# A change to a kernel

A Trainium2 kernel in Tile for eight cores. Each change is traced through the code before it is run; then its result is given, and at the end why.

## The inputs

From the reference program:

~~~python
D_MODEL = 1024
BATCH = 1
SEQ = 256
DEPTH = 1
DEC_BATCH = 1
DEC_SEQ = 256
PAST_LEN = 128
GRID_W = 64
NA_HEADS = 16
NA_HEAD_DIM = 64
NA_WIDTH = NA_HEADS * NA_HEAD_DIM
WIN_R = 8
WIN_C = 16
QCB = WIN_C
KCB = 2 * WIN_C
NCB = GRID_W // QCB
SSD_EXPAND = 2
D_INNER = SSD_EXPAND * D_MODEL
SSD_HEAD_DIM = 64
SSD_HEADS = D_INNER // SSD_HEAD_DIM
SSD_GROUPS = 8
SSD_STATE = 128
SSD_CONV = 5
SSD_CHUNK = 128
CONV_CH = D_INNER + 2 * SSD_GROUPS * SSD_STATE
MEM_TOKENS = 256
MEM_HEADS = 4
MEM_HEAD_DIM = 256
MEM_WIDTH = MEM_HEADS * MEM_HEAD_DIM
N_BRANCH = 3
D_FF = 2816
IN_SIZES = (NA_WIDTH, NA_WIDTH, NA_WIDTH, MEM_WIDTH, D_INNER, CONV_CH, 2 * SSD_HEADS, N_BRANCH * D_MODEL)
IN_WIDTH = 3 * NA_WIDTH + MEM_WIDTH + D_INNER + CONV_CH + 2 * SSD_HEADS + N_BRANCH * D_MODEL
RMS_EPS = 1e-6
NEG_INF = -1e30
kernel_name = 'hybrid_na_ssd_memory_encoder'
_first_inputs = setup_float32
_narrow_inputs = setup_float32
~~~

The reference program's inputs, by name, type and shape, before any split over the cores:

~~~text
x_prompt: bfloat16 [1, 256, 1024]
x_sample: bfloat16 [1, 256, 1024]
mem_prompt: bfloat16 [1, 256, 1024]
mem_sample: bfloat16 [1, 256, 1024]
ffn1_norm: bfloat16 [1, 1024]
ffn1_w_gate: bfloat16 [1, 1024, 2816]
ffn1_w_up: bfloat16 [1, 1024, 2816]
ffn1_w_down: bfloat16 [1, 2816, 1024]
mix_norm: bfloat16 [1, 1024]
w_in: bfloat16 [1, 1024, 13376]
na_q_norm: bfloat16 [1, 64]
na_k_norm: bfloat16 [1, 64]
na_rpb: bfloat16 [1, 16, 15, 31]
conv_w: bfloat16 [1, 5, 4096]
conv_b: bfloat16 [1, 4096]
dt_bias_f: bfloat16 [1, 32]
dt_bias_b: bfloat16 [1, 32]
a_log_f: bfloat16 [1, 32]
a_log_b: bfloat16 [1, 32]
ssd_d: bfloat16 [1, 32]
ssd_norm: bfloat16 [1, 2048]
mem_norm: bfloat16 [1, 1024]
w_mem_kv: bfloat16 [1, 1024, 2048]
mem_q_norm: bfloat16 [1, 256]
mem_k_norm: bfloat16 [1, 256]
w_br_na: bfloat16 [1, 1024, 1024]
w_br_ssd: bfloat16 [1, 2048, 1024]
w_br_mem: bfloat16 [1, 1024, 1024]
w_out: bfloat16 [1, 1024, 1024]
ffn2_norm: bfloat16 [1, 1024]
ffn2_w_gate: bfloat16 [1, 1024, 2816]
ffn2_w_up: bfloat16 [1, 1024, 2816]
ffn2_w_down: bfloat16 [1, 2816, 1024]
~~~

## The kernel

This version passes the check below. Parts that the changes do not touch are left out, as marked.

~~~python
import numpy as np
import concourse.bass as bass
import concourse.tile as tile
from concourse import mybir
BF = mybir.dt.bfloat16
F32 = mybir.dt.float32
F32R = mybir.dt.float32r
I32 = mybir.dt.int32
AF = mybir.ActivationFunctionType
ALU = mybir.AluOpType
AX = mybir.AxisListType
ALL = ("core_a", "core_b", "hbm")
G8 = [list(range(8))]
EPS = 1e-6
O_Q, O_K, O_V, O_QM, O_Z, O_XS, O_B, O_C, O_DT, O_G = (
    0, 1024, 2048, 3072, 4096, 6144, 8192, 9216, 10240, 10304)
MJ = (128, 128, 96)
def input_shard_spec():
    col = (None, None, ALL)
    return {
        "ffn1_w_gate": col, "ffn1_w_up": col, "ffn1_w_down": col,
        "ffn2_w_gate": col, "ffn2_w_up": col, "ffn2_w_down": col,
        "w_br_na": col, "w_br_ssd": col, "w_br_mem": col, "w_out": col,
        "mix_norm": (None, ALL), "ffn2_norm": (None, ALL), "ssd_norm": (None, ALL),
        "dt_bias_f": (None, ALL), "dt_bias_b": (None, ALL),
        "a_log_f": (None, ALL), "a_log_b": (None, ALL), "ssd_d": (None, ALL),
        "na_rpb": (None, ALL, None, None),
    }
def host_constants():
# ... lines 30 to 38 left out
    na = np.tile(na, (2, 4))
    flip = np.kron(np.eye(2), np.eye(64)[::-1]).astype(np.float32)
    return np.concatenate([ident, tri_f, one, tri_b, na, flip], 1).astype(mybir.dt.np(BF))
def kernel(tc: tile.TileContext, ins: dict, outs: list) -> None:
    nc = tc.nc
    V, S, PE, Q, GP = nc.vector, nc.scalar, nc.tensor, nc.sync, nc.gpsimd
# ... lines 45 to 49 left out
    with ExitStack() as es:
# ... lines 51 to 54 left out
        def W(shape, name, dt=BF):
            return wp.tile(shape, dt, name=name)
        def A(shape, name, dt=BF):
            return ap.tile(shape, dt, name=name)
        def T(s, shape, name, dt=BF, bufs=2, tag=None):
            tag = f"{tag or name}_{s}"
            return tp.tile(shape, dt, name=f"{name}_{s}", tag=tag, bufs=bufs)
        def K1(s, shape, name, dt=F32):
            return T(s, shape, name, dt, 4, "k1")
        def K2(s, shape, name, dt=F32):
            return T(s, shape, name, dt, 2, "k2")
        def KH(s, shape, name, dt=BF):
            return T(s, shape, name, dt, 4, "kh")
        def P(s, shape, name, dt=F32):
            return pm.tile(shape, dt, name=f"p_{name}{s}", tag=f"p{s}")
        with tc.block(name='main', schedule_with_timeline_sim=True):
            with ExitStack() as es2:
# ... lines 72 to 74 left out
                def after(d, other, why):
                    tc.add_manual_dep(d.ins, other.ins.name,
                                      mybir.DependencyInfo(mybir.DependencyClass.Sync, mybir.DependencyReason.DATA),
                                      reason=why)
                def ld(out, in_):
                    d = Q.dma_start(out=out, in_=in_)
                    if len(hist) >= 3:
                        after(d, hist[-3], "bounded load queue")
                    hist.append(d)
                    return d
                pending = []
                def later(out, in_):
                    pending.append((out, in_))
                def release(n, trigger=None):
                    for _ in range(min(n, len(pending))):
                        d = ld(*pending.pop(0))
                        if trigger is not None:
                            after(d, trigger, "exchange first")
                def bcast_row(row, n, parts=128):
                    return bass.AP(tensor=row.tensor, offset=row.offset, ap=[[0, parts], [1, n]])
# ... lines 95 to 99 left out
                def load_tok(src, s):
                    t = ap.tile([128, 2, 1024], BF, name=f"xt{s}", tag=f"xt{s}")
                    ld(t[:], src[0].rearrange("(a p) d -> p a d", p=128))
                    return t
                wg, wu, wd = [None, None], [None, None], [None, None]
                def bcast_row(row, n, parts=128):
                    return bass.AP(tensor=row.tensor, offset=row.offset, ap=[[0, parts], [1, n]])
# ... lines 107 to 111 left out
                def load_tok(src, s):
                    t = ap.tile([128, 2, 1024], BF, name=f"xt{s}", tag=f"xt{s}")
                    ld(t[:], src[0].rearrange("(a p) d -> p a d", p=128))
                    return t
                wg, wu, wd = [None, None], [None, None], [None, None]
                def load_gu(i, put=ld):
                    n = f"ffn{i + 1}_w_"
                    t = wp.tile([128, 6144], BF, name="wgu", tag="wgu")
                    wg[i] = t[:, 0:2816].rearrange("p (a f) -> p a f", a=8)
                    wu[i] = t[:, 2816:5632].rearrange("p (a f) -> p a f", a=8)
                    put(wg[i], ins[n + "gate"][0].rearrange("(a p) f -> p a f", p=128))
                    put(wu[i], ins[n + "up"][0].rearrange("(a p) f -> p a f", p=128))
                def load_d(i, put=ld):
                    wd[i] = wp.tile([128, 8, 3, 128], BF, name="wd", tag="wd")
                    w = ins[f"ffn{i + 1}_w_down"][0].rearrange("(r q) c -> q r c", r=8)
                    put(wd[i][:, :, 0:2, :], w[0:256].rearrange("(p j) r c -> p r j c", j=2))
                    put(wd[i][0:96, :, 2, :], w[256:352])
# ... lines 129 to 133 left out
                D = GP
# ... lines 135 to 159 left out
                for e in range(2):
                    D.dma_start(out=Dcol[64 * e:64 * e + 64, :],
                                in_=bass.AP(tensor=dsrc.tensor, offset=dsrc.offset + e, ap=[[0, 64], [2, 2]]))
                load_gu(0)
                xt[1] = load_tok(x_ins[1], 1)
                load_d(0)
                cst = T(1, [128, 768], "cst", BF, 1, "zs")
                ld(cst[:], consts[:, 128:896])
                xo = T(0, [128, 4, 128], "xo", BF, 1, "s_x1")
# ... lines 169 to 175 left out
                wdt = T(0, [128, 8, 64], "wdt", BF, 1, "s_x0")
                later(wch[:, :, 512:640], win[:, :, bass.ds(pid * 128 + O_B, 128)])
                later(wch[:, :, 640:768], win[:, :, bass.ds(pid * 128 + O_C, 128)])
                later(wch[:, :, 256:512], win[:, :, bass.ds(pid * 256 + O_XS, 256)])
                later(wdt[:], win[:, :, O_DT:O_DT + 64])
                for i, o in enumerate((O_Q, O_K, O_V)):
                    later(wtok[:, :, i * 128:(i + 1) * 128], win[:, :, bass.ds(pid * 128 + o, 128)])
                rpbt = T(0, [64, 2, 448], "rpbt", BF, 1, "zs")
                rsrc = ins["na_rpb"][0]
                for h in range(2):
                    Q.dma_start(out=rpbt[:, h, :].rearrange("p (r c) -> p r c", r=7),
                                in_=bass.AP(tensor=rsrc.tensor, offset=rsrc.offset + h * 465 + 4 * 31 - 48,
                                            ap=[[1, 64], [31, 7], [1, 64]]))
                later(wch[:, :, 0:256], win[:, :, bass.ds(pid * 256 + O_Z, 256)])
                memt = wp.tile([128, 6144], BF, name="memt", tag="wgu")
                mt = memt[:, 0:4096].rearrange("p (s a d) -> p s a d", s=2, a=2)
                um = memt[:, 4096:6144].rearrange("p (k t) -> p k t", k=8)
                for s in range(2):
                    later(mt[:, s], m_ins[s][0].rearrange("(a p) d -> p a d", p=128))
                wkv = wp.tile([128, 8, 512], BF, name="wkv", tag="wkv")
                wkv_in = ins["w_mem_kv"][0].rearrange("(a p) f -> p a f", p=128)
                later(wkv[:, :, 0:256], wkv_in[:, :, bass.ds(head * 256, 256)])
                later(wkv[:, :, 256:512], wkv_in[:, :, bass.ds(head * 256 + 1024, 256)])
                later(wqm[:], win[:, :, bass.ds(head * 256 + O_QM, 256)])
                for b in range(3):
                    later(wch[:, :, (6 + b) * 128:(7 + b) * 128], win[:, :, bass.ds(pid * 128 + O_G + 1024 * b, 128)])
                onec = W([128, 1], "onec")
                V.memset(onec[:], 1.0)
# ... lines 204 to 214 left out
                def gain_cols(i):
                    gps = P(0, [128, 16], "g", BF)
                    PE.transpose(gps[:, 0:8], nrow[0:8, :], idb[0:8, 0:8]) if i == 0 else \
                        PE.transpose(gps[:], nrow[:], idb[0:16, 0:16])
                    V.tensor_copy(gcol[:, 8 * i:8 * i + 8], gps[:, 8 * i:8 * i + 8])
# ... lines 220 to 223 left out
                def rsqrt(s, v, n, tag):
                    y = T(s, [128, n], "rs_y" + tag, F32)
                    a = T(s, [128, n], "rs_a" + tag, F32)
                    yi = y[:].bitcast(I32)
                    V.tensor_scalar(yi, v.bitcast(I32), 1, None, op0=ALU.logical_shift_right)
                    V.tensor_scalar(yi, yi, -1, 1597463007, op0=ALU.mult, op1=ALU.add)
                    for _ in range(2):
                        V.scalar_tensor_tensor(a[:], y[:], -0.5, y[:], op0=ALU.mult, op1=ALU.mult)
                        V.tensor_tensor(a[:], a[:], v, op=ALU.mult)
                        V.scalar_tensor_tensor(y[:], a[:], 1.5, y[:], op0=ALU.add, op1=ALU.mult)
                    return y
                def bcast_tok(s, r, name):
                    dgt = K1(s, [128, 2, 128], "diag", F32R)
                    for t in range(2):
                        V.tensor_scalar(dgt[:, t, :], idf, r[:, t:t + 1], None, op0=ALU.mult)
                    ps = P(s, [128, 256], name)
                    PE.matmul(ps[:], onef[:], dgt[:].rearrange("p t c -> p (t c)"), start=True, stop=True)
                    return ps
                def row_scale(s, v, tag):
                    r = rsqrt(s, v, 2, tag)
                    ps = bcast_tok(s, r, "rb")
                    rB = T(s, [128, 256], "rB", F32, 1)
                    S.copy(rB[:], ps[:])
                    return r, rB
                def both(x):
                    return x.unsqueeze(1).to_broadcast([x.shape[0], 2, 256])
                def gain_transpose(s, src, g0, dst):
                    for q in range(4):
                        ps = P(s, [128, 2, 256], "xT", BF)
                        for c in range(2):
                            for t in range(2):
                                k = 2 * q + c
                                PE.transpose(ps[:, c, 128 * t:128 * t + 128], src(t)[:, 128 * k:128 * k + 128], idb[:])
                        S.mul(dst[:, 2 * q, :], ps[:, 0, :], gcol[:, g0 + 2 * q:g0 + 2 * q + 1])
                        vi = V.tensor_scalar(dst[:, 2 * q + 1, :], ps[:, 1, :], gcol[:, g0 + 2 * q + 1:g0 + 2 * q + 2], None,
                                             op0=ALU.mult)
                    return vi.ins
                def token_var(s, src):
                    ssq = T(s, [128, 2], "n_ssq", F32)
                    j0 = K2(s, [128, 1024], "sqa", BF)
                    S.activation(j0[:], src(0), AF.Square, accum_out=ssq[:, 0:1])
                    j1 = K2(s, [128, 1024], "sqb", BF)
                    V.tensor_tensor_reduce(out=j1[:], in0=src(1), in1=src(1), scale=1.0, scalar=0.0,
                                           op0=ALU.mult, op1=ALU.add, accum_out=ssq[:, 1:2])
                    v = T(s, [128, 2], "n_v", F32)
                    V.tensor_scalar(v[:], ssq[:], 1.0 / 1024, EPS, op0=ALU.mult, op1=ALU.add)
                    return v
                RA = [A([128, 6144], f"RA{s}") for s in range(2)]
                OMt = A([128, 4096], "OMt")
                RBt = A([128, 2, 2080], "RBt")
                RB = [RBt[:, s, :] for s in range(2)]
                H = [RA[s][:, 0:6144].rearrange("p (r j f) -> p r j f", r=8, j=3) for s in range(2)]
                ON = [RA[s][:, 0:2048].rearrange("p (r f) -> p r f", r=8) for s in range(2)]
                OS = [RA[s][:, 2048:6144].rearrange("p (r j f) -> p r j f", r=8, j=2) for s in range(2)]
                OM = OMt[:].rearrange("p (r j f) -> p r j f", r=8, j=2)
                XR = [RB[s].rearrange("p (r f) -> p r f", r=8) for s in range(2)]
                XD = RBt[:].rearrange("p s (r f) -> p s r f", r=8)
                XE = [A([128, 2048], f"XE{s}") for s in range(2)]
                MR = [XE[s][:].rearrange("p (r f) -> p r f", r=8) for s in range(2)]
                OUTB = [RB[s][:, 0:2048].rearrange("p (r t f) -> p r t f", r=8, t=2) for s in range(2)]
                shared = [t[:] for t in RA + [RBt, OMt] + XE]
                cc = es2.enter_context(tc.collective(replica_groups=G8, shared_outs=shared, sems=26))
                semi = iter(cc.sems)
                def bcast(dst, src, pat="R p f -> S p R f", loads=0):
                    sem = next(semi)
                    inc = cc.remote_dma_broadcast_einops(dst, src, remote_sem=sem, repeat=pat)
                    trigger = cc.last_trigger
                    cc.wait_inc(sem, inc, acquire=[dst])
                    release(loads, trigger)
                xres = [A([128, 256], f"xres{s}", F32) for s in range(2)]
                def split_scaled(hi, lo, src, g):
                    S.mul(hi, src, g)
                    V.scalar_tensor_tensor(lo, src, g, hi, op0=ALU.mult, op1=ALU.subtract)
                def residual(s):
                    ps = P(s, [128, 256], "xo", BF)
                    for t in range(2):
                        PE.transpose(ps[:, 128 * t:128 * t + 128], xo[:, 2 * s + t, :], idb[:])
                    S.copy(xres[s][:], ps[:])
                def ffn_up(i, s, X, rB, loads=(0, 0, 0), mid=None):
                    hs = ap.tile([128, 3, 256], BF, name=f"hs{s}", tag=f"hs{s}")
                    for j in range(3):
                        m = MJ[j]
                        csl = slice(j, 256, 2) if j < 2 else slice(256, 352)
                        ps = P(s, [128, 2, 256], "up")
                        for q, w in enumerate((wg[i], wu[i])):
                            for k in range(8):
                                mi = PE.matmul(ps[0:m, q, :], w[:, k, csl], X[:, k, 0:256], start=k == 0, stop=k == 7)
                        if j == 0:
                            rB = rB()
                        gr = K2(s, [128, 2, 256], "f_gr")
                        V.tensor_tensor(gr[0:m], ps[0:m], both(rB[0:m]), op=ALU.mult)
                        th = KH(s, [128, 256], "f_th")
                        ai = S.activation(th[0:m], gr[0:m, 0, :], AF.Tanh, scale=0.5)
                        t2 = K1(s, [128, 256], "f_t2")
                        V.scalar_tensor_tensor(t2[0:m], th[0:m], 1.0, gr[0:m, 0, :], op0=ALU.add, op1=ALU.mult)
                        vi = V.tensor_tensor(hs[0:m, j, :], t2[0:m], gr[0:m, 1, :], op=ALU.mult)
                        bcast(H[s][0:m, :, j, :], hs[0:m, j, :], loads=loads[j])
                        if mid is not None and j == 1:
                            mid()
                        if j == 0:
                            first = mi.ins, ai.ins, vi.ins
                    return first, (mi.ins, ai.ins, vi.ins)
                def send_x(i, s, xf, g, loads=0):
                    xs_ = A([128, 260], f"xsend{i}{s}")
                    ai = S.mul(xs_[:, 0:256], xf[:], g)
                    sq = KH(s, [128, 256], "x_sq")
                    V.tensor_tensor(sq[:], xf[:], xf[:], op=ALU.mult)
                    ps = P(s, [128, 2], "xss")
                    for t in range(2):
                        PE.matmul(ps[:, t:t + 1], sq[:, 128 * t:128 * t + 128], onec[:], start=True, stop=True)
                    vi = V.tensor_copy(xs_[:, 256:260].bitcast(F32), ps[:])
                    bcast(XR[s].bitcast(I32), xs_[:].bitcast(I32), loads=loads)
                    return vi.ins, ai.ins
                def recv_norm(i, s):
                    X = XR[s]
                    v = T(s, [128, 2], "rn_v", F32)
                    V.tensor_reduce(v[:], X[:, :, 256:260].bitcast(F32).rearrange("p r t -> p t r"), op=ALU.add, axis=AX.X)
                    V.tensor_scalar(v[:], v[:], 1.0 / 1024, EPS, op0=ALU.mult, op1=ALU.add)
                    r, rB = row_scale(s, v[:], "x")
                    ev = evs[:, s, :]
                    if i == 0:
                        V.tensor_scalar(ev, v[:], EPS, None, op0=ALU.mult)
                    return X, r, rB, ev
                def ffn1_down(s):
                    ps = P(s, [128, 256], "dn")
                    n = 0
                    for j in range(3):
                        for r in range(8):
                            PE.matmul(ps[:], wd[0][0:MJ[j], r, j, :], H[s][0:MJ[j], r, j, :], start=n == 0, stop=n == 23)
                            n += 1
                    x1 = xres[s]
                    V.scalar_tensor_tensor(x1[:], ps[:], 0.25, xres[s][:], op0=ALU.mult, op1=ALU.add)
                    return x1
                evs = A([128, 2, 2], "evs", F32)
                kTm = A([128, 2, 2, 256], "kTm")
                vm = A([128, 2, 256], "vm")
                def mem_kv(s):
                    def src(t):
                        return mt[:, bass.ds(half, 1), t, :].rearrange("p o d -> p (o d)")
                    gain_transpose(s, src, 8, um)
                    v = token_var(s, src)
                    rm = rsqrt(s, v[:], 2, "n")
                    ev = T(s, [128, 2], "mk_ev", F32)
                    V.tensor_scalar(ev[:], v[:], EPS, None, op0=ALU.mult)
                    kn = K2(s, [128, 2, 256], "kn", F32)
                    ssq = T(s, [128, 2], "mk_s", F32)
                    pss = []
                    for t in range(2):
                        ps = P(s, [128, 512], "kv")
                        for k in range(8):
                            PE.matmul(ps[:], um[:, k, 128 * t:128 * t + 128], wkv[:, k, :], start=k == 0, stop=k == 7)
                        S.mul(vm[:, t, :], ps[:, 256:512], rm[:, t:t + 1])
                        junk = KH(s, [128, 256], "mk_j")
                        S.activation(junk[:], ps[:, 0:256], AF.Square, accum_out=ssq[:, t:t + 1])
                        pss.append(ps)
                    V.scalar_tensor_tensor(ssq[:], ssq[:], 1.0 / 256, ev[:], op0=ALU.mult, op1=ALU.add)
                    r = rsqrt(s, ssq[:], 2, "mk")
                    for t in range(2):
                        V.tensor_scalar(kn[:, t, :], pss[t][:, 0:256], r[:, t:t + 1], None, op0=ALU.mult)
                    pst = P(s, [128, 2, 256], "kT")
                    for t in range(2):
                        for j in range(2):
                            PE.transpose(pst[:, j, 128 * t:128 * t + 128], kn[:, t, 128 * j:128 * j + 128], idf)
                    for j in range(2):
                        split_scaled(kTm[:, j, 0, :], kTm[:, j, 1, :], pst[:, j, :], cols[:, 32 + j:33 + j])
                def load_branch():
                    wo = W([128, 8, 128], "wo")
                    wbr = wp.tile([128, 32, 128], BF, name="wkv", tag="wkv")
                    wbn, wbs = wbr[:, 0:8, :], wbr[:, 8:24, :]
                    wbm = wbr[:, 24:32, :].rearrange("p (h j) c -> p h j c", j=2)
                    later(wbn, ins["w_br_na"][0].rearrange("(k p) c -> p k c", p=128))
                    later(wbs, ins["w_br_ssd"][0].rearrange("(k p) c -> p k c", p=128))
                    later(wbm, ins["w_br_mem"][0].rearrange("(h p j) c -> p h j c", p=128, j=2))
                    later(wo[:], ins["w_out"][0].rearrange("(k p) c -> p k c", p=128))
                    return wo, wbn, wbs, wbm
                def mem_attn(s):
                    ps = P(s, [128, 2, 256], "mq")
                    for t in range(2):
                        for k in range(8):
                            PE.matmul(ps[:, t, :],
                                      XD[:, bass.ds(half, 1), k, 128 * t:128 * t + 128].rearrange("p o c -> p (o c)"),
                                      wqm[:, k, :], start=k == 0, stop=k == 7)
                    ssq = T(s, [128, 2], "mk_s", F32)
                    for t in range(2):
                        junk = KH(s, [128, 256], "mk_j")
                        S.activation(junk[:], ps[:, t, :], AF.Square, accum_out=ssq[:, t:t + 1])
                    eh = evs[:, bass.ds(half, 1), :].rearrange("p o c -> p (o c)")
                    V.scalar_tensor_tensor(ssq[:], ssq[:], 1.0 / 256, eh, op0=ALU.mult, op1=ALU.add)
                    r = rsqrt(s, ssq[:], 2, "mk")
                    qn = K2(s, [128, 2, 256], "m_qn")
                    for t in range(2):
                        V.tensor_scalar(qn[:, t, :], ps[:, t, :], r[:, t:t + 1], None, op0=ALU.mult)
                    pst = P(s, [128, 2, 256], "mqT")
                    for j in range(2):
                        for t in range(2):
                            PE.transpose(pst[:, j, 128 * t:128 * t + 128], qn[:, t, 128 * j:128 * j + 128], idf)
                    qT = K2(s, [128, 2, 2, 256], "mq_T", BF)
                    for j in range(2):
                        split_scaled(qT[:, j, 0, :], qT[:, j, 1, :], pst[:, j, :], gsc[:, 3 + j:4 + j])
                    ss = P(s, [128, 2, 256], "ms")
                    mx = T(s, [128, 2], "m_mx", F32)
                    l = T(s, [128, 2], "m_l", F32)
                    p = K1(s, [128, 2, 256], "m_p", BF)
                    for t in range(2):
                        n = 0
                        for a, b in ((0, 0), (1, 0), (0, 1)):
                            for j in range(2):
                                PE.matmul(ss[:, t, :], qT[:, j, a, 128 * t:128 * t + 128], kTm[:, j, b, :],
                                          start=n == 0, stop=n == 5)
                                n += 1
                    V.tensor_reduce(mx[:], ss[:], op=ALU.max, axis=AX.X, negate=True)
                    for t in range(2):
                        S.activation(p[:, t, :], ss[:, t, :], AF.Exp, bias=mx[:, t:t + 1], accum_out=l[:, t:t + 1])
                    V.reciprocal(l[:], l[:])
                    for t in range(2):
                        V.tensor_scalar(p[:, t, :], p[:, t, :], l[:, t:t + 1], None, op0=ALU.mult)
                    ppt = P(s, [128, 2, 256], "mpT", BF)
                    for t in range(2):
                        for u in range(2):
                            PE.transpose(ppt[:, u, 128 * t:128 * t + 128], p[:, t, 128 * u:128 * u + 128], idb[:])
                    pT = K1(s, [128, 2, 256], "m_pT", BF)
                    S.copy(pT[:], ppt[:])
                    po = P(s, [128, 2, 256], "mo")
                    for j in range(2):
                        for u in range(2):
                            PE.matmul(po[:, j, :], vm[:, u, j:256:2], pT[:, u, :], start=u == 0, stop=u == 1)
                    om = A([128, 2, 256], "om")
                    S.copy(om[:], po[:])
                    bcast(OM, om[:], "R p j f -> S p R j f")
                def tok_proj(s, X, rt, ev):
                    qkT = A([128, 2, 256], f"qkT{s}")
                    vt = A([128, 2, 128], f"vt{s}")
                    dtx = A([128, 2, 8], f"dtx{s}", F32)
                    ssq = T(s, [128, 2, 4], "qk_s", F32)
                    pss = []
                    for t in range(2):
                        ps = P(s, [128, 392], "tok")
                        for k in range(8):
                            PE.matmul(ps[:], X[:, k, 128 * t:128 * t + 128], wtok[:, k, :], start=k == 0, stop=k == 7)
                        V.scalar_tensor_tensor(dtx[:, t, :], ps[:, 384:392], rt[:, t:t + 1], dtbf[:], op0=ALU.mult, op1=ALU.add)
                        sq = K1(s, [128, 256], "qk_sq")
                        S.activation(sq[:], ps[:, 0:256], AF.Square)
                        S.mul(vt[:, t, :], ps[:, 256:384], rt[:, t:t + 1])
                        V.tensor_reduce(ssq[:, t, :], sq[:].rearrange("p (g c) -> p g c", g=4), op=ALU.add, axis=AX.X)
                        V.tensor_scalar(ssq[:, t, :], ssq[:, t, :], 1.0 / 64, ev[:, t:t + 1], op0=ALU.mult, op1=ALU.add)
                        pss.append(ps)
                    r = rsqrt(s, ssq[:].rearrange("p t g -> p (t g)"), 8, "qk")
                    qkn = K2(s, [128, 2, 256], "qkn", F32)
                    for t in range(2):
                        V.tensor_tensor(qkn[:, t, :].rearrange("p (g c) -> p g c", g=4),
                                        pss[t][:, 0:256].rearrange("p (g c) -> p g c", g=4),
                                        r[:, 4 * t:4 * t + 4].unsqueeze(2).to_broadcast([128, 4, 64]), op=ALU.mult)
                    pst = P(s, [128, 2, 256], "qkT")
                    for t in range(2):
                        for i in range(2):
                            PE.transpose(pst[:, i, 128 * t:128 * t + 128], qkn[:, t, 128 * i:128 * i + 128], idf)
                    S.mul(qkT[:, 0, :], pst[:, 0, :], gsc[:, 2:3])
                    S.mul(qkT[:, 1, :], pst[:, 1, :], gk_na)
                    return qkT, vt, dtx
                def na_attn(s, qkT, vt):
                    mx = T(s, [128, 4], "na_mx", F32)
                    nm = T(s, [128, 4], "na_nm", F32)
                    l = T(s, [128, 4], "na_l", F32)
                    ph = []
                    for h in range(2):
                        ps = P(s, [128, 2, 256], "nas")
                        hp = slice(64 * h, 64 * h + 64)
                        for qt in range(2):
                            PE.matmul(ps[:, qt, :], qkT[hp, 0, 128 * qt:128 * qt + 128], qkT[hp, 1, :], start=True, stop=True)
                        sc = K2(s, [128, 2, 256], "na_s", F32)
                        p = T(s, [128, 2, 256], "na_p")
                        for qt in range(2):
                            i = 2 * h + qt
                            V.tensor_tensor_reduce(out=sc[:, qt, :], in0=ps[:, qt, :], in1=nab[:, i, :], scale=1.0,
                                                   scalar=-1e30, op0=ALU.add, op1=ALU.max, accum_out=mx[:, i:i + 1])
                        V.tensor_scalar(nm[:, 2 * h:2 * h + 2], mx[:, 2 * h:2 * h + 2], -1.0, None, op0=ALU.mult)
                        for qt in range(2):
                            i = 2 * h + qt
                            S.activation(p[:, qt, :], sc[:, qt, :], AF.Exp, bias=nm[:, i:i + 1], accum_out=l[:, i:i + 1])
                        V.reciprocal(l[:, 2 * h:2 * h + 2], l[:, 2 * h:2 * h + 2])
                        for qt in range(2):
                            i = 2 * h + qt
                            V.tensor_scalar(p[:, qt, :], p[:, qt, :], l[:, i:i + 1], None, op0=ALU.mult)
                        ph.append(p)
                    po = P(s, [128, 256], "nao")
                    for h in range(2):
                        pst = P(s, [128, 2, 256], "npT", BF)
                        for kt in range(2):
                            for qt in range(2):
                                PE.transpose(pst[:, kt, 128 * qt:128 * qt + 128],
                                             ph[h][:, qt, 128 * kt:128 * kt + 128], idb[:])
                        pT = K1(s, [128, 2, 256], "na_pT", BF)
                        S.copy(pT[:], pst[:])
                        for kt in range(2):
                            PE.matmul(po[64 * h:64 * h + 64, :], vt[:, kt, 64 * h:64 * h + 64], pT[:, kt, :],
                                      start=kt == 0, stop=kt == 1)
                    on = A([128, 256], f"on{s}")
                    S.copy(on[:], po[:])
                    bcast(ON[s], on[:], loads=4 if s == 0 else 0)
                def ch_proj(s, X, c, out):
                    for k in range(8):
                        PE.matmul(out, wch[:, k, 128 * c:128 * c + 128], X[:, k, 0:256], start=k == 0, stop=k == 7)
                def conv_in(s, X, nrm):
                    xr = ap.tile([128, 4, 516], BF, name=f"xt{s}", tag=f"xt{s}")
                    raw, xc = xr[:, :, 0:260], xr[:, :, 260:516]
                    V.memset(raw[:, :, 0:2], 0.0)
                    V.memset(raw[:, :, 258:260], 0.0)
                    for c0 in (2, 0):
                        ps = P(s, [128, 2, 256], "cin")
                        for c in range(2):
                            ch_proj(s, X, 2 + c0 + c, ps[:, c, :])
                        if c0 == 2:
                            nrm = nrm()
                            rB = nrm[2]
                        V.tensor_tensor(raw[:, c0:c0 + 2, 2:258], ps[:], both(rB[:]), op=ALU.mult)
                        pc = P(s, [128, 2, 256], "conv")
                        for c in range(2):
                            for t in range(5):
                                PE.matmul(pc[:, c, :], dg[:, (c0 + c) * 5 + t, :], raw[:, c0 + c, t:t + 256],
                                          start=t == 0, stop=t == 4)
                        for c in range(2):
                            bcol = cwh[:, 20 + c0 + c:21 + c0 + c]
                            th = KH(s, [128, 256], "c_th")
                            S.activation(th[:], pc[:, c, :], AF.Tanh, bias=bcol)
                            y = K1(s, [128, 256], "c_y")
                            S.activation(y[:], pc[:, c, :], AF.Identity, bias=bcol)
                            V.scalar_tensor_tensor(xc[:, c0 + c, :], th[:], 1.0, y[:], op0=ALU.add, op1=ALU.mult)
                    return xc, nrm
                def ssd_dt(s, dtx):
                    z = T(s, [128, 2, 8], "s_z", F32, 1)
                    S.activation(z[:], dtx[:], AF.Abs)
                    S.activation(z[:], z[:], AF.Exp, scale=-1.0)
                    y = T(s, [128, 2, 8], "s_y", F32, 1)
                    w = T(s, [128, 2, 8], "s_w", F32, 1)
                    e = T(s, [128, 2, 8], "s_e", F32, 1)
                    V.scalar_tensor_tensor(y[:], z[:], -0.3069, z[:], op0=ALU.mult, op1=ALU.mult)
                    V.tensor_tensor(y[:], y[:], z[:], op=ALU.add)
                    V.tensor_scalar(w[:], z[:], 1.0, None, op0=ALU.add)
                    for _ in range(2):
                        S.activation(e[:], y[:], AF.Exp, scale=-1.0)
                        V.tensor_tensor(e[:], e[:], w[:], op=ALU.mult)
                        V.scalar_tensor_tensor(y[:], e[:], -1.0, y[:], op0=ALU.add, op1=ALU.add)
                    dt_ = T(s, [128, 2, 8], "s_dt", F32, 1)
                    V.scalar_tensor_tensor(dt_[:], dtx[:], 0.0, y[:], op0=ALU.max, op1=ALU.add)
                    dA = T(s, [128, 2, 8], "s_dA", F32, 1)
                    V.tensor_tensor(dA[:], dt_[:], nea[:].unsqueeze(1).to_broadcast([128, 2, 8]), op=ALU.mult)
                    dAr_ = T(s, [128, 2, 8], "s_dAr", F32R, 1)
                    V.tensor_copy(dAr_[:], dA[:])
                    return dt_, dA, dAr_[:].unsqueeze(3).to_broadcast([128, 2, 8, 128])
                def ssd_decay(s, dA, dAr):
                    E = [XE[s][:, 0:1536].rearrange("p (h c) -> p h c", h=4), T(s, [128, 4, 384], "s_E1", BF, 1)[:]]
                    for j2 in range(2):
                        sgs = []
                        for d in range(2):
                            sg = K2(s, [128, 2, 2, 128], "s_sg", F32R)
                            V.tensor_tensor(sg[:], strict[:, d, :].unsqueeze(1).unsqueeze(1).to_broadcast([128, 2, 2, 128]),
                                            dA[:, :, 4 * d + 2 * j2:4 * d + 2 * j2 + 2].unsqueeze(3).to_broadcast([128, 2, 2, 128]),
                                            op=ALU.mult)
                            sgs.append(sg)
                        for i in range(2):
                            j = 2 * j2 + i
                            sg = sgs[0]
                            pf = P(s, [128, 384], "sf")
                            PE.matmul(pf[:, 0:256], sg[:, 0, i, :], cumf, start=True, stop=False)
                            PE.matmul(pf[:, 128:256], dAr[:, 1, j, :], cumf[:, 0:128], start=False, stop=True)
                            PE.matmul(pf[:, 256:384], sg[:, 1, i, :], cumf[:, 0:128], start=True, stop=True)
                            S.activation(E[0][:, j, :], pf[:], AF.Exp)
                        for i in range(2):
                            j = 2 * j2 + i
                            h = 4 + j
                            sg = sgs[1]
                            pb = P(s, [128, 384], "sb")
                            PE.matmul(pb[:, 128:384], sg[:, 1, i, :], cumb, start=True, stop=False)
                            PE.matmul(pb[:, 128:256], dAr[:, 0, h, :], cumb[:, 128:256], start=False, stop=True)
                            PE.matmul(pb[:, 0:128], sg[:, 0, i, :], cumb[:, 128:256], start=True, stop=True)
                            S.activation(E[1][:, j, :], pb[:], AF.Exp)
                    return E
                def z_gate(s, X, rB):
                    pz = P(s, [128, 2, 256], "z")
                    for j in range(2):
                        ch_proj(s, X, j, pz[:, j, :])
                    gz = K2(s, [128, 2, 256], "gz")
                    V.tensor_tensor(gz[:], pz[:], both(rB[:]), op=ALU.mult)
                    th = T(s, [128, 2, 256], "z_th", BF, 1)
                    S.activation(th[:], gz[:], AF.Tanh, scale=0.5)
                    zs = T(s, [128, 2, 256], "zs", F32, 1)
                    V.scalar_tensor_tensor(zs[:], th[:], 1.0, gz[:], op0=ALU.add, op1=ALU.mult)
                    return zs
                def ssd(s, xc, dt_, E, zs):
                    pcb = P(s, [128, 2, 256], "cb")
                    for st in range(2):
                        PE.matmul(pcb[:, st, :], xc[:, 2, 128 * st:128 * st + 128], xc[:, 3, :], start=True, stop=True)
                    cbF = T(s, [128, 384], "s_cbF", BF, 1)
                    cbB = T(s, [128, 384], "s_cbB", BF, 1)
                    V.tensor_tensor(cbF[:, 0:256], pcb[:, 0, :], mf[:, 0:256], op=ALU.mult)
                    V.tensor_tensor(cbF[:, 256:384], pcb[:, 1, 128:256], mf[:, 256:384], op=ALU.mult)
                    V.tensor_tensor(cbB[:, 0:128], pcb[:, 0, 0:128], mb[:, 0:128], op=ALU.mult)
                    V.tensor_tensor(cbB[:, 128:384], pcb[:, 1, :], mb[:, 128:384], op=ALU.mult)
                    pxt = P(s, [128, 2, 256], "xk", BF)
                    for j in range(2):
                        for t in range(2):
                            PE.transpose(pxt[:, t, 128 * j:128 * j + 128], xc[:, j, 128 * t:128 * t + 128], idb[:])
                    xd = [T(s, [128, 2, 256], f"s_x{d}", BF, 1) for d in range(2)]
                    for d in range(2):
                        V.tensor_tensor(xd[d][:].rearrange("p t (h c) -> p t h c", h=4),
                                        pxt[:].rearrange("p t (h c) -> p t h c", h=4),
                                        dt_[:, :, 4 * d:4 * d + 4].unsqueeze(3).to_broadcast([128, 2, 4, 64]), op=ALU.mult)
                    yz = T(s, [128, 2, 256], "s_yz", BF, 1)
                    sq = T(s, [128, 2, 256], "s_sq", BF, 1)
                    for j in range(2):
                        for d, c in enumerate((cbF, cbB)):
                            V.tensor_tensor(E[d][:, 2 * j:2 * j + 2, :], E[d][:, 2 * j:2 * j + 2, :],
                                            c[:].unsqueeze(1).to_broadcast([128, 2, 384]), op=ALU.mult)
                        p = P(s, [128, 256], "sy")
                        for i in range(2):
                            h = 2 * j + i
                            o = p[64 * i:64 * i + 64, :]
                            hc = slice(64 * h, 64 * h + 64)
                            PE.matmul(o, xd[0][:, 0, hc], E[0][:, h, 0:256], start=True, stop=False)
                            PE.matmul(o, xd[1][:, 1, hc], E[1][:, h, 128:384], start=False, stop=False)
                            PE.matmul(o[:, 128:256], xd[0][:, 1, hc], E[0][:, h, 256:384], start=False, stop=False)
                            PE.matmul(o[:, 0:128], xd[1][:, 0, hc], E[1][:, h, 0:128], start=False, stop=True)
                        yd = K1(s, [128, 256], "s_yd")
                        V.scalar_tensor_tensor(yd[:], xc[:, j, :], Dcf[:, j:j + 1], p[:], op0=ALU.mult, op1=ALU.add)
                        V.tensor_tensor(yz[:, j, :], yd[:], zs[:, j, :], op=ALU.mult)
                        S.activation(sq[:, j, :], yz[:, j, :], AF.Square)
                    pss = P(s, [128, 2], "sss")
                    for t in range(2):
                        for j in range(2):
                            PE.matmul(pss[:, t:t + 1], sq[:, j, 128 * t:128 * t + 128], onec[:], start=j == 0, stop=j == 1)
                    v = T(s, [128, 2], "s_v", F32)
                    V.tensor_scalar(v[:], pss[:], 0.25 / 256, EPS, op0=ALU.mult, op1=ALU.add)
                    r = rsqrt(s, v[:], 2, "s")
                    rb = bcast_tok(s, r, "sr")
                    os_ = A([128, 2, 256], f"os{s}")
                    for j in range(2):
                        V.scalar_tensor_tensor(os_[:, j, :], yz[:, j, :], gsc[:, j:j + 1], rb[:], op0=ALU.mult, op1=ALU.mult)
                    bcast(OS[s], os_[:], "R p j f -> S p R j f", loads=4 if s else 0)
                def gates(s, X, rB):
                    gt = ap.tile([128, 3, 256], BF, name=f"gt{s}", tag=f"hs{s}")
                    for b in range(3):
                        ps = P(s, [128, 256], "gt")
                        ch_proj(s, X, 6 + b, ps[:])
                        gg = K1(s, [128, 256], "gg")
                        V.tensor_tensor(gg[:], ps[:], rB[:], op=ALU.mult)
                        S.activation(gt[:, b, :], gg[:], AF.Tanh, scale=0.5)
                    return gt
                def merge(s, gt, x1):
                    wo, wbn, wbs, wbm = wbranch
                    pn = P(s, [128, 256], "bn")
                    for r in range(8):
                        PE.matmul(pn[:], wbn[:, r, :], ON[s][:, r, :], start=r == 0, stop=r == 7)
                    ta = K1(s, [128, 256], "g_a")
                    V.scalar_tensor_tensor(ta[:], gt[:, 0, :], 1.0, pn[:], op0=ALU.add, op1=ALU.mult)
                    pme = P(s, [128, 256], "bm")
                    n = 0
                    for h in range(4):
                        for j in range(2):
                            PE.matmul(pme[:], wbm[:, h, j, :], OM[:, 2 * h + s, j, :], start=n == 0, stop=n == 7)
                            n += 1
                    tb = K1(s, [128, 256], "g_b")
                    V.scalar_tensor_tensor(tb[:], gt[:, 2, :], 1.0, pme[:], op0=ALU.add, op1=ALU.mult)
                    V.tensor_tensor(ta[:], ta[:], tb[:], op=ALU.add)
                    psd = P(s, [128, 256], "bs")
                    for k in range(16):
                        PE.matmul(psd[:], wbs[:, k, :], OS[s][:, k // 2, k % 2, :], start=k == 0, stop=k == 15)
                    tc_ = K1(s, [128, 256], "g_c")
                    V.scalar_tensor_tensor(tc_[:], gt[:, 1, :], 1.0, psd[:], op0=ALU.add, op1=ALU.mult)
                    mg = A([128, 256], f"mg{s}")
                    V.tensor_tensor(mg[:], ta[:], tc_[:], op=ALU.add)
                    bcast(MR[s], mg[:])
                def out_proj(s, x1):
                    wo = wbranch[0]
                    po = P(s, [128, 256], "wo")
                    for r in range(8):
                        PE.matmul(po[:], wo[:, r, :], MR[s][:, r, :], start=r == 0, stop=r == 7)
                    V.scalar_tensor_tensor(x1[:], po[:], 0.5, x1[:], op0=ALU.mult, op1=ALU.add)
                    return x1
                def x2_tok(s, x2):
                    ps = P(s, [128, 2, 128], "x2t")
                    for t in range(2):
                        PE.transpose(ps[:, t, :], x2[:, 128 * t:128 * t + 128], idf)
                    xk = A([128, 2, 128], f"x2t{s}", F32)
                    S.copy(xk[:], ps[:])
                    return xk
                def ffn2_down(s, x2t):
                    ob = A([128, 2, 128], f"ob{s}")
                    ps = P(s, [128, 2, 128], "dn2")
                    for t in range(2):
                        n = 0
                        for j in range(3):
                            for r in range(8):
                                PE.matmul(ps[:, t, :], H[s][0:MJ[j], r, j, 128 * t:128 * t + 128], wd[1][0:MJ[j], r, j, :],
                                          start=n == 0, stop=n == 23)
                                n += 1
                    V.scalar_tensor_tensor(ob[:], ps[:], 0.25, x2t[:], op0=ALU.mult, op1=ALU.add)
                    bcast(OUTB[s], ob[:], "R p j f -> S p R j f")
                    for t in range(2):
                        Q.dma_start(out=outs[s][0][128 * t:128 * t + 128, :].rearrange("p (r c) -> p r c", r=8),
                                    in_=OUTB[s][:, :, t, :])
                x1 = [None, None]
                sx = []
                def down_a():
                    x1[0] = ffn1_down(0)
                    sx.append(send_x(0, 0, x1[0], gcs[0], loads=2))
                gcs = []
                release(1)
                for s in range(2):
                    u0 = MR[s]
                    xsrc = lambda t, s=s: xt[s][:, t, :]
                    xe = gain_transpose(s, xsrc, 0, u0)
                    v = token_var(s, xsrc)
                    if s == 1:
                        with tc.issue_after(last[0]), tc.issue_after(xe):
# ... lines 738 to 749 left out
                            gcs.append(gmix)
                    first, last = ffn_up(0, s, u0, lambda s=s, v=v: row_scale(s, v[:], "n")[1], loads=(1, 1, 2) if s == 0 else (1, 1, 1),
                                         mid=down_a if s else None)
                with tc.issue_after(first[0]), tc.issue_after(first[1]), tc.issue_after(first[2]):
                    gain_cols(1)
# ... lines 755 to 776 left out
                with tc.issue_after(last[0]), tc.issue_after(sx[0][1]), tc.issue_after(sx[0][0]):
                    residual(1)
                    dg = W([128, 20, 128], "dg")
                    for ch in range(4):
                        for t in range(5):
                            col = (t * 2 + ch) if ch < 2 else (10 + 5 * (ch - 2) + t)
                            if ch < 2:
                                S.mul(dg[:, ch * 5 + t, :], idb[:], cwh[:, col:col + 1])
                            else:
                                V.tensor_scalar(dg[:, ch * 5 + t, :], idb[:], cwh[:, col:col + 1], None, op0=ALU.mult)
                    V.tensor_copy(wtok[:, :, 384:388], wdt[:, :, bass.ds(pid * 4, 4)])
                    V.tensor_copy(wtok[:, :, 388:392], wdt[:, :, bass.ds(pid * 4 + 32, 4)])
                    dtbf = W([128, 8], "dtbf", F32)
                    V.tensor_copy(dtbf[:], dtb[:])
                    nea = W([128, 8], "nea", F32)
                    S.activation(nea[:], alg[:], AF.Exp)
                    V.tensor_scalar(nea[:], nea[:], -1.0, None, op0=ALU.mult)
                    Dcf = W([128, 2], "Dcf", F32)
                    V.tensor_copy(Dcf[:], Dcol[:])
                x1[1] = ffn1_down(1)
                send_x(0, 1, x1[1], gmix, loads=2)
                release(4)
                wbranch = load_branch()
                gts = [None, None]
                st = [None, None]
                for s in range(2):
                    X = XR[s]
                    xc, (_, rt, rB, ev) = conv_in(s, X, lambda s=s: recv_norm(0, s))
                    qkT, vt, dtx = tok_proj(s, X, rt, ev)
                    dt_, dA, dAr = ssd_dt(s, dtx)
                    E = ssd_decay(s, dA, dAr)
                    zs = z_gate(s, X, rB)
                    na_attn(s, qkT, vt)
                    if s:
                        mem_kv(s)
                        mem_attn(s)
                        load_gu(1, later)
                        load_d(1, later)
                    ssd(s, xc, dt_, E, zs)
                    gts[s] = gates(s, X, rB)
                x2t = [None, None]
                for s in range(2):
                    merge(s, gts[s], x1[s])
                for s in range(2):
                    x2 = out_proj(s, x1[s])
                    send_x(1, s, x2, gf2)
                    x2t[s] = x2_tok(s, x2)
                for s in range(2):
                    ffn_up(1, s, XR[s], lambda s=s: recv_norm(1, s)[2])
                for s in range(2):
                    ffn2_down(s, x2t[s])
~~~

## The check

Each version is built for the chip and then run in the instruction-level simulator with its race detector on. The run must end, and the outputs must be finite and agree with the reference within bounds. A version can fail by a data race, a semaphore race, a deadlock, NaN or inf, wrong values, a read of memory that it has not written, or a refusal by the build. The simulator fills memory that was never written with NaN and refuses most reads of bytes that still belong to an earlier tile. Tile gives a tile its slot at its first write; tiles of one tag take their slots in the order in which the code first writes them, while other ready work may be reordered; a deadlock over slots is found when the kernel is built. The race detector takes semaphore waits and drains, with what follows from them, as order. Queue order serves between TensorE's matmuls and transposes, except in the row-tile case below; on another engine it does not order a compute instruction's write after an earlier compute instruction's read, whatever the distance. It also counts as data races, when nothing orders them, two engines on one PSUM bank and 32-partition quadrant, reads included; two matmuls from different row tiles of one tiling mode into one bank and quadrant; and two Pool instructions in which different Q7 cores both read or both write the same 16 partitions, the cores being counted from each operand's start partition. A wait on an engine's compute instruction covers its earlier compute instructions. Most reads of SBUF or PSUM bytes last written under another tensor's name are refused, padding included.

## Change 1, to the kernel above

~~~diff
--- before.py
+++ after.py
@@ -396,7 +396,7 @@
                     later(wbm, ins["w_br_mem"][0].rearrange("(h p j) c -> p h j c", p=128, j=2))
                     later(wo[:], ins["w_out"][0].rearrange("(k p) c -> p k c", p=128))
                     return wo, wbn, wbs, wbm
-                def mem_attn(s):
+                def mem_attn(s, loads):
                     ps = P(s, [128, 2, 256], "mq")
                     for t in range(2):
                         for k in range(8):
@@ -449,7 +449,7 @@
                             PE.matmul(po[:, j, :], vm[:, u, j:256:2], pT[:, u, :], start=u == 0, stop=u == 1)
                     om = A([128, 2, 256], "om")
                     S.copy(om[:], po[:])
-                    bcast(OM, om[:], "R p j f -> S p R j f")
+                    bcast(OM, om[:], "R p j f -> S p R j f", loads=loads)
                 def tok_proj(s, X, rt, ev):
                     qkT = A([128, 2, 256], f"qkT{s}")
                     vt = A([128, 2, 128], f"vt{s}")
@@ -480,7 +480,7 @@
                     S.mul(qkT[:, 0, :], pst[:, 0, :], gsc[:, 2:3])
                     S.mul(qkT[:, 1, :], pst[:, 1, :], gk_na)
                     return qkT, vt, dtx
-                def na_attn(s, qkT, vt):
+                def na_attn(s, qkT, vt, loads):
                     mx = T(s, [128, 4], "na_mx", F32)
                     nm = T(s, [128, 4], "na_nm", F32)
                     l = T(s, [128, 4], "na_l", F32)
@@ -519,7 +519,7 @@
                                       start=kt == 0, stop=kt == 1)
                     on = A([128, 256], f"on{s}")
                     S.copy(on[:], po[:])
-                    bcast(ON[s], on[:], loads=4 if s == 0 else 0)
+                    bcast(ON[s], on[:], loads=loads)
                 def ch_proj(s, X, c, out):
                     for k in range(8):
                         PE.matmul(out, wch[:, k, 128 * c:128 * c + 128], X[:, k, 0:256], start=k == 0, stop=k == 7)
@@ -609,7 +609,7 @@
                     zs = T(s, [128, 2, 256], "zs", F32, 1)
                     V.scalar_tensor_tensor(zs[:], th[:], 1.0, gz[:], op0=ALU.add, op1=ALU.mult)
                     return zs
-                def ssd(s, xc, dt_, E, zs):
+                def ssd(s, xc, dt_, E, zs, loads):
                     pcb = P(s, [128, 2, 256], "cb")
                     for st in range(2):
                         PE.matmul(pcb[:, st, :], xc[:, 2, 128 * st:128 * st + 128], xc[:, 3, :], start=True, stop=True)
@@ -658,7 +658,7 @@
                     os_ = A([128, 2, 256], f"os{s}")
                     for j in range(2):
                         V.scalar_tensor_tensor(os_[:, j, :], yz[:, j, :], gsc[:, j:j + 1], rb[:], op0=ALU.mult, op1=ALU.mult)
-                    bcast(OS[s], os_[:], "R p j f -> S p R j f", loads=4 if s else 0)
+                    bcast(OS[s], os_[:], "R p j f -> S p R j f", loads=loads)
                 def gates(s, X, rB):
                     gt = ap.tile([128, 3, 256], BF, name=f"gt{s}", tag=f"hs{s}")
                     for b in range(3):
@@ -797,31 +797,46 @@
                 send_x(0, 1, x1[1], gmix, loads=2)
                 release(4)
                 wbranch = load_branch()
-                gts = [None, None]
-                st = [None, None]
-                for s in range(2):
+                st = [{}, {}]
+                def front(s):
+                    d = st[s]
                     X = XR[s]
-                    xc, (_, rt, rB, ev) = conv_in(s, X, lambda s=s: recv_norm(0, s))
+                    xc, (_, rt, rB, ev) = conv_in(s, X, lambda: recv_norm(0, s))
                     qkT, vt, dtx = tok_proj(s, X, rt, ev)
-                    dt_, dA, dAr = ssd_dt(s, dtx)
-                    E = ssd_decay(s, dA, dAr)
-                    zs = z_gate(s, X, rB)
-                    na_attn(s, qkT, vt)
-                    if s:
-                        mem_kv(s)
-                        mem_attn(s)
-                        load_gu(1, later)
-                        load_d(1, later)
-                    ssd(s, xc, dt_, E, zs)
-                    gts[s] = gates(s, X, rB)
-                x2t = [None, None]
-                for s in range(2):
-                    merge(s, gts[s], x1[s])
-                for s in range(2):
+                    d.update(X=X, xc=xc, rB=rB, qkT=qkT, vt=vt)
+                    d["dt"], d["dA"], dAr = ssd_dt(s, dtx)
+                    d["E"] = ssd_decay(s, d["dA"], dAr)
+                def z_part(s):
+                    st[s]["zs"] = z_gate(s, st[s]["X"], st[s]["rB"])
+                def na_part(s, loads=0):
+                    na_attn(s, st[s]["qkT"], st[s]["vt"], loads)
+                def ssd_part(s, loads=0):
+                    ssd(s, st[s]["xc"], st[s]["dt"], st[s]["E"], st[s]["zs"], loads)
+                def gate_part(s):
+                    st[s]["gt"] = gates(s, st[s]["X"], st[s]["rB"])
+                def x2_part(s):
                     x2 = out_proj(s, x1[s])
                     send_x(1, s, x2, gf2)
-                    x2t[s] = x2_tok(s, x2)
-                for s in range(2):
-                    ffn_up(1, s, XR[s], lambda s=s: recv_norm(1, s)[2])
-                for s in range(2):
-                    ffn2_down(s, x2t[s])
+                    st[s]["x2t"] = x2_tok(s, x2)
+                front(0)
+                z_part(0)
+                na_part(0, 4)
+                load_gu(1, later)
+                load_d(1, later)
+                ssd_part(0, 2)
+                mem_kv(1)
+                mem_attn(1, 2)
+                gate_part(0)
+                front(1)
+                merge(0, st[0]["gt"], x1[0])
+                z_part(1)
+                na_part(1)
+                x2_part(0)
+                ssd_part(1)
+                gate_part(1)
+                ffn_up(1, 0, XR[0], lambda: recv_norm(1, 0)[2])
+                merge(1, st[1]["gt"], x1[1])
+                x2_part(1)
+                ffn2_down(0, st[0]["x2t"])
+                ffn_up(1, 1, XR[1], lambda: recv_norm(1, 1)[2])
+                ffn2_down(1, st[1]["x2t"])
~~~

### Trace

1. The hunks, in order.
   - `mem_attn(s, loads)`: a new parameter, and the last `bcast(OM, ...)` now releases `loads` pending loads.
   - `na_attn(..., loads)` and `ssd(..., loads)`: the counts on `bcast(ON[s], ...)` and `bcast(OS[s], ...)` come from the caller.
   - The driver: the per-`s` loop becomes `front`, `z_part`, `na_part`, `ssd_part`, `gate_part`, `x2_part`, with values kept in `st[s]`. The new order is front(0), z(0), na(0,4), load_gu/load_d(1), ssd(0,2), mem_kv(1), mem_attn(1,2), gate(0), front(1), merge(0), z(1), na(1), x2(0), ssd(1), gate(1), ffn_up(1,0), merge(1), x2(1), ffn2_down(0), ffn_up(1,1), ffn2_down(1).
   - Touched: load queue, tags `wgu`, `wkv`, `wd`, `hs{s}`, `rB_s`, `p{s}`, shared buffers RA, RBt, OMt, XE, and `evs`. No shape changes.

2. Do the load counts still drain `pending`? The printed `later` calls before the driver are wch B, C, XS, wdt (4), wtok (7), Z (8), two mt (10), two wkv (12), wqm (13), three gates (16). The printed releases are 1, then 1+1+2, then 1+1+1 plus 2 inside `down_a`, then 2 and 4, making 16. Left-out lines may add entries or releases, but the change does not alter them. `load_branch` adds 4, and `na_part(0, 4)` releases these. `load_gu` and `load_d` add 4, released as 2 in `ssd_part(0, 2)` and 2 in `mem_attn(1, 2)`. The count ends at zero, and `wd[1]` and `wg[1]` are loaded before `ffn_up(1, 0)`.

3. Does the early `load_gu(1)` overwrite `memt`, which shares tag `wgu`? Its first DMA is now traced in `ssd_part(0, 2)`, before `mem_kv(1)` writes `um` and reads `mt`. If the tag has one slot, that DMA waits until every access to `memt` is done. Could that wait close a cycle? It stands in queue Q behind the four branch loads, of which `wbn` waits in the same way for `wkv`, also read by `mem_kv(1)`. `mem_kv` needs `mt`, `wkv` and gain columns, all from loads traced earlier, those of `mt` and `wkv` already placed ahead in Q. No later Q entry feeds it, and the broadcast triggers precede the loads, not the reverse. The wait resolves once `mem_kv` finishes, so no cycle appears.

4. Do remote writes land on buffers another core still reads?
   - XR[0] is rewritten by `send_x(1, 0, ...)` in x2(0). A sender gets there only after `MR[0]` arrived from all cores, so every core has made `mg0`, which needs its own `gt0` (the last XR[0] projection), ON[0], OS[0] and OM. `mem_attn`'s read of XD precedes its OM broadcast.
   - MR[0] lies on XE[0], where `E[0]` lived. The sender needs OS[0] from all cores, and each was sent after that core's `ssd` used `E`.
   - H[0] lies over ON[0] and OS[0] in RA[0]. `ffn_up(1, 0)` needs x2 from all cores, hence each core's merge(0).
   - OUTB[0] lies over XR[0], last read by `ffn_up(1, 0)`, and `ffn2_down(0)` needs H[0] from every core.
   The data flow orders all four, and the same chain holds for index 1.

5. Can the rings with suffix `_0` and `_1` deadlock under the new order? `gt0` is on `hs0`, is read by merge(0), and is followed by the `hs` of `ffn_up(1, 0)`. `gt1` on `hs1` is read by merge(1) before `ffn_up(1, 1)`. `rB_0` (one buffer) is read last by `gates(0)`, and its next writer is `recv_norm(1, 0)`; `rB_1` is finished by `gates(1)` before `recv_norm(1, 1)`. `p1` tiles held across calls are only those inside one function, such as `pss` in `mem_kv`, which is unchanged. No tile is held across a request for its own successor.

6. Which inputs does the moved `mem_attn(1)` take, and who writes them before it? `kTm` and `vm` come from `mem_kv(1)` just above. `wqm` is loaded. `XD[:, bass.ds(half, 1), ...]` covers XR[0] and XR[1], both filled by `send_x(0, 0)` and `send_x(0, 1)`. Those close. Another input is `eh = evs[:, bass.ds(half, 1), :]`.

7. Who writes `evs`? It is declared `evs = A([128, 2, 2], "evs", F32)` with no memset beside it. The only printed writer is in `recv_norm`: `ev = evs[:, s, :]` and `if i == 0: V.tensor_scalar(ev, v[:], EPS, None, op0=ALU.mult)`. Row 0 is written by `recv_norm(0, 0)`, called through `conv_in` in front(0). Row 1 is written by `recv_norm(0, 1)`, called in front(1). In the earlier code `conv_in(1, ...)` ran at the top of the `s = 1` trip, so both rows were written before `mem_attn(1)`. Now `mem_attn(1, 2)` is traced before `front(1)`.

8. Can scheduling rescue that? Tile takes dependencies in trace order: the read of `evs` comes first and the later row-1 write becomes a write after that read. The scheduler must therefore hold the row-1 write back behind the read, so reordering cannot supply the value. It is not a race either, since the two are ordered, only the wrong way round.

9. Does any core use row 1? `half` itself is set in left-out lines. Its use in `OM[:, 2 * h + s, j, :]` takes rank `2h + s` as head h of sequence s, and `mt[:, bass.ds(half, 1), ...]` picks that sequence's memory. So the odd ranks have `half = 1`. On core 0 the read hits row 0, which is good. On core 1 `V.scalar_tensor_tensor(ssq[:], ssq[:], 1.0 / 256, eh, ...)` reads `evs[:, 1, :]`, 8 bytes per partition with no value yet. The same holds on cores 3, 5 and 7.

10. What follows on such a core? Fresh bytes hold NaN. `ssq` becomes NaN, `rsqrt` multiplies by it, and `qn`, the scores and `om` follow, reaching OM on all cores. If the slot were instead reused ground, the bytes would belong to an earlier tile and the read itself is refused. Either way the first event is the read of unwritten `evs` bytes.

11. The remaining new lines: the lambda `lambda: recv_norm(0, s)` sits in `front(s)`, so `s` binds per call. The `st` keys `zs`, `gt`, `x2t`, `dt` and `E` are each stored before use. `gf2` and `x1` are set earlier. These close.

12. Weighing: the loads, the shared buffers and the rings hold by data flow. The `evs` read comes ahead of its only writer on every schedule, on half the cores. The forecast is a read of never-written memory; NaN further on is its consequence and the nearest alternative label.

Verdict before the run: it reads memory that it has not written, or goes out of bounds (chance of passing: 4 in 100).

### Result

The version read memory that it had not written, or went out of bounds.

~~~text
concourse.bass_interp.WorkerFailure: Worker process crashed during simulation: 2 (exit code 1), 4 (exit code 1), 6 (exit code 1), 8 (exit code 1)
Worker 2 raised RuntimeError: Attempt to read data for sbuf tensor evs_206 (id: 41) accessed memory that's uninitialized
(The other workers' errors are in this exception's `raised`, and on stderr.)
~~~

## Trying a fix

Steps 7 to 9 found this: `evs_206` is `evs`, whose row 1 only `front(1)` writes, after `mem_attn(1, 2)` reads it. Workers 2, 4, 6 and 8 are likely ranks 1, 3, 5 and 7, where `half` is 1. The call belongs between `front(1)` and `merge(0)`.

~~~diff
--- before.py
+++ after.py
@@ -826,7 +826,7 @@
                 ssd_part(0, 2)
                 mem_kv(1)
-                mem_attn(1, 2)
                 gate_part(0)
                 front(1)
+                mem_attn(1, 2)
                 merge(0, st[0]["gt"], x1[0])
                 z_part(1)
~~~

Both rows of `evs` are now written before the read. Neither `gate_part(0)` nor `front(1)` broadcasts, so the sends keep their order, and the two `wd` loads still precede `ffn2_down(0)`. No tile is added. `OM` is still sent before `merge(0)` and `XD` read before `send_x(1, 0)`. The remaining risk is a second fault of the reordered driver in rings or remote writes, none of which shows in the printed lines. Chance of passing: 88 in 100.

The patched version passed the check.

The run confirms that reading `evs` after `front(1)` suffices; `half` per rank stays a guess at left-out lines, marked likely, and the patched version was not run on a chip. The patch cures the fault. It gives up the place of `mem_attn(1, 2)` ahead of `front(1)`, and with it the earlier `OM` send and release of the two `wd` loads. Moving `front(1)` up, ahead of `mem_attn(1, 2)`, is another place to mend; that version was not run.

## Why change 1 failed

The deciding rule is the check's: most reads of memory that was never written fail, this VectorE read of `evs` among them, and Tile takes dependencies in trace order, so no schedule supplies a later write. Before the change, `conv_in` of the `s = 1` trip ran `recv_norm(0, 1)` first. A chip's result would not be spared: it would add whatever bytes that row held, not the intended `v` times `EPS`, to the query variance. How far outputs would drift is not run.

The trace in hindsight. One detail of step 9 is false: the quoted `OM[:, 2 * h + s, j, :]` does not use `half`; it only shows that rank `2h + s` holds head h of sequence s, from which the value of `half` is inferred. Steps 6 to 9 decided it. The recounts of step 2 hold: 16 printed queued loads against 16 printed releases, 4 branch loads against 4, then 4 more against 2 + 2. Step 9 rested on an inference about the left-out `half`; four failing workers support it. Step 3 left the slot count of `wgu` open; the patched version keeps the order of the loads and still traces the `wgu` loads before `mem_kv(1)`, so that order builds and passes there. The NaN spreading in step 10 is not what the run shows: worker 2 stopped with an error at the read itself.

To carry over. When a reorder moves a consumer ahead of a stage, list every tensor the consumer reads and find its writers, including side writes inside helpers such as `evs` in `recv_norm`, for every index the cores can select.
